# A change to a kernel

A Trainium2 kernel in Tile for eight cores. Each change is traced through the code before it is run; then its result is given, and at the end why.

## The inputs

From the reference program:

~~~python
D_MODEL = 1024
BATCH = 1
SEQ = 256
DEPTH = 2
GRID_W = 64
CTX_LEN = 256
HEAD_DIM = 64
D_MIX = D_MODEL
CONV_CH = D_MIX // 4
NA_HEADS = (3 * D_MIX // 8) // HEAD_DIM
NA_DIM = NA_HEADS * HEAD_DIM
SW_HEADS = (D_MIX - CONV_CH - NA_DIM) // HEAD_DIM
SW_KV_HEADS = 2
SW_DIM = SW_HEADS * HEAD_DIM
SW_KV_DIM = SW_KV_HEADS * HEAD_DIM
CONV_WIDTH = 3
NA_WIN_R = 8
NA_WIN_C = 16
NA_QB = 16
NA_KB = NA_QB + NA_WIN_C
SW_RADIUS = 128
SW_BLOCK = 128
ROPE_THETA = 10000.0
D_FF = 2816
N_EXPERTS = 8
TOP_K = 2
D_FF_EXPERT = 3584
N_DENSE = (DEPTH + 1) // 2
N_MOE = DEPTH // 2
EPS = 1e-6
NEG_INF = -1e30
Q_SPLITS = [CONV_CH, 2 * CONV_CH, 3 * CONV_CH, 3 * CONV_CH + NA_DIM]
KV_OFF = 3 * CONV_CH + NA_DIM + SW_DIM
KV_SPLITS = [NA_DIM, 2 * NA_DIM, 2 * NA_DIM + SW_KV_DIM]
KV_WIDTH = 2 * NA_DIM + 2 * SW_KV_DIM
D_IN = KV_OFF + KV_WIDTH
kernel_name = "hybrid_ctxprefix_conv_natten_swa_moe"
_drawn_inputs = setup_float32
def setup_float32(seed: int = 0) -> dict:
    key = jax.random.key(0)
    ks = iter(jax.random.split(key, 24))
    def nrm(shape, scale):
        return jax.random.normal(next(ks), shape, jnp.float32) * scale
    return {
        'x': nrm((BATCH, SEQ, D_MODEL), 1.0),
        'c': nrm((BATCH, D_MODEL), 1.0),
        'ctx': nrm((BATCH, CTX_LEN, D_MODEL), 1.0),
        'c_ctx': nrm((D_MODEL,), 1.0),
        'w_ada': nrm((DEPTH, D_MODEL, 6 * D_MODEL), 0.5 * D_MODEL ** -0.5),
        'b_ada': nrm((DEPTH, 6 * D_MODEL), 0.02),
        'g_norm1': 1.0 + nrm((DEPTH, D_MODEL), 0.02),
        'g_norm2': 1.0 + nrm((DEPTH, D_MODEL), 0.02),
        'w_in': nrm((DEPTH, D_MODEL, D_IN), D_MODEL ** -0.5),
        'conv_w': nrm((DEPTH, CONV_WIDTH, CONV_CH), CONV_WIDTH ** -0.5),
        'na_rpb': nrm((DEPTH, NA_HEADS, 2 * NA_WIN_R - 1, 2 * NA_WIN_C - 1), 0.1),
        'sw_sink': nrm((DEPTH, SW_HEADS), 0.5),
        'g_mix': 1.0 + nrm((DEPTH, D_MIX), 0.02),
        'w_out': nrm((DEPTH, D_MIX, D_MODEL), D_MIX ** -0.5),
        'ffn_w_gate': nrm((N_DENSE, D_MODEL, D_FF), D_MODEL ** -0.5),
        'ffn_w_up': nrm((N_DENSE, D_MODEL, D_FF), D_MODEL ** -0.5),
        'ffn_w_down': nrm((N_DENSE, D_FF, D_MODEL), D_FF ** -0.5),
        'w_router': nrm((N_MOE, D_MODEL, N_EXPERTS), D_MODEL ** -0.5),
        'moe_w_gate': nrm((N_MOE, N_EXPERTS, D_MODEL, D_FF_EXPERT), D_MODEL ** -0.5),
        'moe_w_up': nrm((N_MOE, N_EXPERTS, D_MODEL, D_FF_EXPERT), D_MODEL ** -0.5),
        'moe_w_down': nrm((N_MOE, N_EXPERTS, D_FF_EXPERT, D_MODEL), D_FF_EXPERT ** -0.5),
        'g_final': 1.0 + nrm((D_MODEL,), 0.02),
    }
def setup_float32(seed=0):
    import zlib
    import numpy as np
    out = dict(_drawn_inputs(seed))
    spreads = {}
    factors = {'g_norm1': 3.727,
     'g_norm2': 3.225,
     'na_rpb': 8.0,
     'sw_sink': 8.0,
     'g_mix': 4.162,
     'g_final': 2.737}
    for name, (base, spread) in spreads.items():
        noise = np.random.default_rng([zlib.crc32(name.encode()), seed]).standard_normal(out[name].shape)
        drawn = base * np.exp(spread * noise) if base else spread * noise
        out[name] = __import__('jax').numpy.asarray(drawn.astype(out[name].dtype))
    for name, factor in factors.items():
        out[name] = (out[name] * factor).astype(out[name].dtype)
    return out
def setup_inputs():
    return {k: jnp.asarray(v).astype(jnp.bfloat16) for k, v in setup_float32(0).items()}
~~~

## The kernel

This version passes the check below. Parts that the changes do not touch are left out, as marked.

~~~python
import numpy as np
import ml_dtypes
import concourse.bass as bass
from concourse import mybir
from contextlib import ExitStack
BF = mybir.dt.bfloat16
F16 = mybir.dt.float16
F32 = mybir.dt.float32
I16 = mybir.dt.int16
I32 = mybir.dt.int32
U32 = mybir.dt.uint32
ALU = mybir.AluOpType
# ... lines 13 to 43 left out
def _tables():
# ... lines 45 to 47 left out
    col = (t % 64).astype(np.float32)[:, None] * inv
    tab = np.zeros((2, 128, 516), np.float32)
    tab[0, :, 0:256] = 1.0
    for d in range(128):
        h, i = (d % 64) // 32, d % 16
        ang = (row if h == 0 else col)[:, i]
# ... lines 54 to 76 left out
def kernel(tc, ins, outs):
    nc = tc.nc
    V, S, G, T, Q = nc.vector, nc.scalar, nc.gpsimd, nc.tensor, nc.sync
# ... lines 80 to 84 left out
    with ExitStack() as es:
        cp = es.enter_context(tc.sbuf_pool(name="const", bufs=1))
        wk = es.enter_context(tc.sbuf_pool(name="work", bufs=2))
# ... lines 88 to 90 left out
        es.enter_context(tc.manual_schedule(engines={ET.PE, ET.DVE, ET.Activation, ET.SP}))
# ... lines 92 to 95 left out
        def pst():
            return ps("t", 2)
# ... lines 98 to 112 left out
        def bulk(dst, src, cost=None):
# ... lines 114 to 123 left out
            chunks.append((dma, size))
# ... lines 125 to 129 left out
        S.dma_start(out=ccb[:, 1:2], in_=ins["c_ctx"][:].unsqueeze(1))
# ... lines 131 to 137 left out
        identb, rev, tri, rot = (pk[:, 128 * i:128 * i + 128] for i in range(4))
        rows1 = cp.tile([96, 128], BF, name="rows1")
        S.dma_start(out=rows1[:], in_=ins["b_ada"].rearrange("l (b c) -> (l b) c", c=128))
        rows2 = cp.tile([40, 128], BF, name="rows2")
        S.dma_start(out=rows2[0:16, :], in_=ins["g_norm1"].rearrange("l (b c) -> (l b) c", c=128))
        S.dma_start(out=rows2[16:32, :], in_=ins["g_norm2"].rearrange("l (b c) -> (l b) c", c=128))
        S.dma_start(out=rows2[32:40, :], in_=ins["g_final"].rearrange("(b c) -> b c", c=128))
# ... lines 145 to 156 left out
        rcv_all = wk.tile([128, 2, 8, 256], F16, name="rcv_all", tag="rcv", bufs=1)
# ... lines 158 to 163 left out
        ucv = [cp.tile([32, 258], F16, name=f"ucv{st}") for st in range(2)]
# ... lines 165 to 175 left out
        s1 = (1 - s).with_bounds(min_val=0, max_val=1)
        cex = cp.tile([128, 2], F32, name="cex")
        S.activation(cex[:], ccb[:], ACT.Exp, scale=-1.0)
        V.tensor_scalar_add(cex[:], cex[:], 1.0)
        V.reciprocal(cex[:], cex[:])
        cact = cp.tile([128, 2], F16, name="cact")
        V.tensor_tensor(out=cact[:], in0=cex[:], in1=ccb[:], op=ALU.mult)
# ... lines 183 to 186 left out
        def load_rpb(l, eng, after=None):
            for u, (h, blk) in enumerate(((hA, s), (hA, s1), (hB, s))):
                f = wk.tile([128, 4, 64], BF, name=f"rpf{l}{u}", tag=f"rpf{l}{u}", bufs=1)
                h6 = (h - a * 6).with_bounds(min_val=0, max_val=5)
                off = (h6 * 465 + (6 - 2 * blk) * 31).with_bounds(min_val=0, max_val=5 * 465 + 6 * 31)
# ... lines 192 to 200 left out
        WQ, WK, WC, WV = 0, 128, 256, 352
        def load_win(l):
            w = win[l] = big([128, 8, 480], BF, f"win{l}")
            src = ins["w_in"][l].rearrange("(k p) c -> p k c", p=128)
            def ld(lo, n, off, mx):
                off = off.with_bounds(min_val=0, max_val=mx)
# ... lines 207 to 231 left out
        Q.dma_start(out=mask2[:], in_=d_mask[bass.ds((a * 2 + s).with_bounds(min_val=0, max_val=3), 1)].rearrange("o p (u t) -> p (o u) t", u=2))
        next(w0)
        n_coll = [0]
        def gather(dst, src, rearrange=False):
            n_coll[0] += 1
            with tc.high_priority(), tc.collective(replica_groups=RG, shared_outs=[dst], sems=1, stream=f"s{n_coll[0]}") as cc:
                (r,) = cc.sems
                if rearrange:
                    inc = cc.remote_dma_broadcast_einops(dst, src, remote_sem=r, rearrange="R p S f -> S p R f")
                else:
                    inc = cc.remote_dma_broadcast_einops(dst, src, remote_sem=r, repeat="R p f -> S p R f")
                cc.wait_inc(r, inc, acquire=[dst])
        ada = [cp.tile([128, 48, 2], F32, name=f"ada{l}") for l in range(2)]
# ... lines 245 to 256 left out
        def ada_recv(l, lo, hi, dst):
            n = hi - lo
            if lo or l:
# ... lines 260 to 263 left out
                G.tensor_tensor(out=ada[l][:, lo:hi, :], in0=t[:, 0, :].rearrange("p (n t) -> p n t", t=2),
# ... lines 265 to 268 left out
            V.tensor_tensor(out=ada[l][:, lo:hi, :], in0=red[:],
# ... lines 270 to 282 left out
        for i, h in ((0, hA), (1, hB)):
            G.dma_start(out=sinkb[:, i, :], in_=ins["sw_sink"][:, bass.ds((h - a * 6).with_bounds(min_val=0, max_val=5), 1)].rearrange("l o -> o l").partition_broadcast(128))
        for i, h in ((0, hA), (1, hB)):
            G.dma_start(out=gmb[64 * i:64 * i + 64, :], in_=ins["g_mix"][:, bass.ds((256 + h * 64).with_bounds(min_val=256, max_val=960), 64)].rearrange("l c -> c l"))
# ... lines 287 to 292 left out
        G.tensor_scalar(nsink[:], in0=sinkb[:], scalar1=fsk, scalar2=osk, op0=ALU.mult, op1=ALU.add)
        G.tensor_scalar_mul(nsink[:], nsink[:], -1.0)
        dcw = cp.tile([32, 2, 3, 32], BF, name="dcw")
        for l in range(2):
            for w in range(3):
                G.tensor_scalar(dcw[:, l, w, :], in0=identb[0:32, 0:32], scalar1=cwf[:, l, w:w + 1], scalar2=None, op0=ALU.mult)
# ... lines 299 to 302 left out
        ident = cp.tile([128, 128], F16, name="ident")
# ... lines 304 to 311 left out
        def rstd(mean, n, nm, pool=False):
# ... lines 313 to 316 left out
            else:
                ln = wk.tile([128, n], F32, name="ln" + nm, tag="rst_l", bufs=3)
                S.activation(ln[:], mean, ACT.Ln)
                S.activation(r[:], ln[:], ACT.Exp, scale=-0.5)
            return r
        def sumsq_v(st):
            V.tensor_tensor_reduce(out=junk2, in0=xt[st][:, 0, :], in1=xt[st][:, 0, :], scale=1.0 / 1024, scalar=0.0, op0=ALU.mult, op1=ALU.add, accum_out=ssx[:, st, 0:1])
        def sumsq_s(st):
            S.activation(junk, xt[st][:, 1, :], ACT.Square, scale=1.0 / 32, accum_out=ssx[:, st, 1:2])
        def first_diag(st, between=None):
# ... lines 327 to 330 left out
            d = wk.tile([128, 2, 2, 128], F16, name="fdg", tag="PT", bufs=2)
# ... lines 332 to 336 left out
            for t in range(2):
                V.scalar_tensor_tensor(d[:, t, 1, :], in0=ident[:], scalar=r[:, t:t + 1], in1=d[:, t, 0, :], op0=ALU.mult, op1=ALU.subtract)
# ... lines 339 to 345 left out
        def modulate_first(st, on_act=(1, 3, 5, 7)):
            yi = wk.tile([128, 8, 260], I16, name="yfirst", tag=f"yall{st}", bufs=1)
            y = yi[:].bitcast(F16)
            for k in range(8):
                src = xTp[st][k // 2][:, (k % 2) * 256:(k % 2) * 256 + 256]
                if k in on_act:
                    S.activation(y[:, k, 0:256], src, ACT.Identity, scale=aall[:, k, st:st + 1], bias=ada[0][:, k, st:st + 1])
                else:
                    V.tensor_scalar(y[:, k, 0:256], in0=src, scalar1=aall[:, k, st:st + 1], scalar2=ada[0][:, k, st:st + 1], op0=ALU.mult, op1=ALU.add)
            yy[st] = y
        def own_residual(st):
            pt = pst()
# ... lines 358 to 379 left out
        def norm_rows(st, hl):
            pt = pst()
# ... lines 382 to 384 left out
        def set_shift(l, j):
            t = shc[l, j] = cp.tile([128, 8, 2], F16, name=f"shc{l}{j}")
            G.tensor_copy(t[:], ada[l][:, 8 * j:8 * j + 8, :])
        def shift_cols(l, j, parts, name):
            pt = pst()
# ... lines 390 to 406 left out
        bias = {}
        for u in range(3):
            bias[0, u] = bias[1, u] = bias_pad[u]
        def make_bias(l, units=(0, 1, 2)):
            for u in units:
                half = u % 2
                pt = pst()
                T.matmul(pt[:, 0:256], lhsT=rev, rhs=rpf[l, u][:].rearrange("p r c -> p (r c)"), start=True, stop=True)
                V.scalar_tensor_tensor(bias[l, u][:, 0:256], in0=pt[:, 0:256], scalar=f8, in1=mask2[:, half, :], op0=ALU.mult, op1=ALU.add)
        kT = {}
        vv = {}
        def kv_tiles(l):
            kT[l] = wk.tile([128, 512], F16, name=f"kT{l}", tag="kT", bufs=1)
            vv[l] = wk.tile([128, 4, 128], F16, name=f"vv{l}", tag="vv", bufs=1)
# ... lines 421 to 431 left out
        def put_v(l, st, pv):
            if l == 0:
                S.copy(vv[l][:, 2 * st:2 * st + 2, :], pv[:, 0:256].rearrange("p (t c) -> p t c", t=2))
            else:
                for t in range(2):
                    V.scalar_tensor_tensor(vv[l][:, 2 * st + t, :], in0=pv[:, t * 128:(t + 1) * 128], scalar=rcol[st][:, t:t + 1], in1=bc["v"][:, st, :], op0=ALU.mult, op1=ALU.add)
        def rope_in(l, pt):
            q16 = wk.tile([128, 256], F16, name="q16", tag="q16", bufs=2)
            if l == 0:
                S.copy(q16[:], pt[:, 0:256])
            else:
                V.tensor_tensor(out=q16[:], in0=pt[:, 0:256], in1=Rb[0][:], op=ALU.mult)
            return q16
        def rope_rot(q16):
            pr = pst()
            T.matmul(pr[:, 0:256], lhsT=rot, rhs=q16[:], start=True, stop=True)
            return pr
        def rope_sum(q16, pr, outs_, cols=None):
            t1 = wk.tile([128, 256], F32, name="rt1", tag="rt1", bufs=1)
            t2 = wk.tile([128, 256], F32, name="rt2", tag="rt2", bufs=1)
            if cols is None:
                V.tensor_tensor(out=t1[:], in0=q16[:], in1=cos, op=ALU.mult)
                V.tensor_tensor(out=t2[:], in0=pr[:, 0:256], in1=sin, op=ALU.mult)
            else:
                V.scalar_tensor_tensor(t1[:], in0=q16[:], scalar=cols[0], in1=cos, op0=ALU.add, op1=ALU.mult)
                V.scalar_tensor_tensor(t2[:], in0=pr[:, 0:256], scalar=cols[1], in1=sin, op0=ALU.add, op1=ALU.mult)
            for dst, sl in outs_:
                V.tensor_tensor(out=dst, in0=t1[:, sl], in1=t2[:, sl], op=ALU.add)
        def q_tile(st):
            return wk.tile([128, 256], F16, name="qo", tag=f"qo{st}", bufs=1)
        def q_outs(qo):
            return [(qo[:, i * 128:(i + 1) * 128], bass.ds((blk * 128).with_bounds(min_val=0, max_val=128), 128)) for i, blk in ((0, s), (1, s1))]
        def conv_in(l, st, pc):
# ... lines 465 to 468 left out
            if l:
                h = wk.tile([32, 256], F32, name="cvh", tag="cvy1", bufs=1)
                S.copy(h[:], pc[0:32, 0:256])
                for t_, i in ((e[:, 0, :], 2), (h[:], 0), (e[:, 1, :], 1)):
                    G.tensor_tensor(out=t_, in0=t_, in1=Rb[st][0:32, :], op=ALU.mult)
                    G.tensor_scalar(t_, in0=t_, scalar1=bc["c"][:, i, st:st + 1], scalar2=None, op0=ALU.add)
                G.tensor_tensor(out=u[:, 1:257], in0=h[:], in1=e[:, 0, :], op=ALU.mult)
            else:
                h = wk.tile([32, 256], F32, name="cvh", tag="cvy1", bufs=1)
                S.copy(h[:], pc[0:32, 0:256])
                G.tensor_tensor(out=u[:, 1:257], in0=h[:], in1=e[:, 0, :], op=ALU.mult)
            return pc, u, e
        def conv_taps(l, st, pc, u, e):
# ... lines 482 to 485 left out
            V.tensor_tensor(out=y[:], in0=pc[0:32, 256:512], in1=e[:, 1, :], op=ALU.mult)
# ... lines 487 to 490 left out
        def conv_square(y):
            sq = wk.tile([32, 256], BF, name="cvsq", tag="cvsq", bufs=1)
            S.activation(sq[:], y[:], ACT.Square, scale=1.0 / 16)
# ... lines 494 to 501 left out
        def mixer(l, st, qo, conv, fill):
# ... lines 503 to 507 left out
            pay = payi[:].bitcast(F16)
            po = pss()
            rows = [slice(64, 128) if u == 2 else slice(0, 64) for u in range(3)]
            qc = [slice(128, 256) if u == 1 else slice(0, 128) for u in range(3)]
            pS, P, rs, PT, d = {}, {}, {}, {}, {}
            def scores(u):
                pS[u] = pS[0][:, 256:512] if st == 1 and u == 1 else mm()
                T.matmul(pS[u][:, 0:W], lhsT=qo[rows[u], qc[u]], rhs=kT[l][rows[u], k0:k0 + W], start=True, stop=True)
            def soft(u):
                negm = wk.tile([128, 1], F32, name="negm", tag="negm", bufs=4)
                V.tensor_tensor_reduce(out=spt[u][:, c0:512], in0=pS[u][:, 0:W], in1=bias[l, u] if st == 0 else zb[:, 0:256],
                                       scale=-0.125, scalar=nsink[:, u // 2, l:l + 1], op0=ALU.add, op1=ALU.min, accum_out=negm[:])
                P[u] = wk.tile([128, 516], F16, name="P", tag="P", bufs=3)
                rs[u] = wk.tile([128, 1], F32, name="rs", tag="rs", bufs=4)
                S.activation(P[u][:, 0:W + 1], spt[u][:, c0:513], ACT.Exp, bias=negm[:], scale=-1.0, accum_out=rs[u][:])
            def diag(u):
                ri = wk.tile([128, 1], F32, name="ri", tag="ri", bufs=4)
                V.reciprocal(ri[:], rs[u][:])
                d[u] = wk.tile([128, 128], F16, name="dg", tag="dg", bufs=3)
                V.tensor_scalar_mul(d[u][:], ident[:], ri[:])
            def turn(u, copy=S.copy):
                pT = pst()
                for kt in range(nk):
                    T.matmul(pT[:, kt * 128:(kt + 1) * 128], lhsT=P[u][:, kt * 128:(kt + 1) * 128], rhs=d[u][:], start=True, stop=True)
                if st == 0 and u == 2:
                    PT[u] = wk.tile([128, 768], F32, name="PTR", tag="R", bufs=1)[:, 0:256].bitcast(F16)
                else:
                    PT[u] = wk.tile([128, 512], F16, name="PT", tag="PT", bufs=2)
                copy(PT[u][:, 0:W], pT[:, 0:W])
            def values(u):
                out_ = po2 if u == 2 else po
                for kt in range(nk):
                    T.matmul(out_[rows[u], qc[u]], lhsT=vv[l][:, (kt if st == 0 else 2 + kt), rows[u]], rhs=PT[u][:, kt * 128:(kt + 1) * 128], start=kt == 0, stop=kt == nk - 1)
# ... lines 541 to 581 left out
            S.activation(sq[0:64, :], po[0:64, 0:256], ACT.Square, scale=384 ** -0.5)
# ... lines 583 to 587 left out
            psm = pst()
# ... lines 589 to 591 left out
            S.activation(sq[64:128, 0:128], po2[64:128, 0:128], ACT.Square, scale=384 ** -0.5)
# ... lines 593 to 620 left out
        def own_ada(l, j0, j1):
            G.tensor_copy(adao[l][:, j0:j1, :],
                          ada[l][:].rearrange("p (j f) t -> p j f t", j=6)[:, j0:j1, bass.ds(pid, 1), :].rearrange("p j o t -> p j (o t)"))
        def a_own(l, j, gi, name):
            t = cp.tile([128, 2], F32, name=name)
            G.tensor_scalar(t[:], in0=adao[l][:, j, :], scalar1=1.0, scalar2=gcol[:, gi:gi + 1], op0=ALU.add, op1=ALU.mult)
            return t
        def outproj(l, st, mx, warm=0):
# ... lines 629 to 634 left out
            m16 = mx.bitcast(F16)
# ... lines 636 to 643 left out
            res.append(pc[:, 0:256])
            dummy(warm)
            R = wk.tile([128, 768], F32, name="R", tag="R", bufs=1)
            g1 = adao[l][:, 2, st:st + 1]
            def spread():
                p1 = pst()
                bcast(hl, range(4), p1)
                p2 = pst()
                bcast(hl, range(4, 6), p2)
                for i in range(3):
                    src = (p1, p2)[i // 2][:, 256 * (i % 2):256 * (i % 2) + 256]
                    if l and i == 0:
                        V.tensor_scalar(R[:, 0:256], in0=src, scalar1=g1, scalar2=None, op0=ALU.mult)
                    elif l:
                        S.mul(R[:, 256 * i:256 * i + 256], src, g1)
                    else:
                        S.copy(R[:, 256 * i:256 * i + 256], src)
            spread()
            for g in range(2):
                po = (pst if g and (l or st) else mm)()[:, 0:256]
# ... lines 664 to 669 left out
                res.append(po)
                dummy(warm)
            yield
            om = wk.tile([128, 3, 256], F32, name="om", tag="snd0", bufs=1)
            m_ = [om[:, i, :] for i in range(3)]
            for i in range(2):
                V.tensor_tensor(out=m_[i], in0=res[i], in1=R[:, 256 * i:256 * i + 256], op=ALU.mult)
# ... lines 677 to 680 left out
            V.tensor_tensor(out=m_[2], in0=res[2], in1=R[:, 512:768], op=ALU.mult)
# ... lines 682 to 684 left out
            else:
                V.scalar_tensor_tensor(xres[st][:], in0=m_[2], scalar=g1, in1=xres[st][:], op0=ALU.mult, op1=ALU.add)
            yield
        def send_norm(st, acol):
            yi = wk.tile([128, 260], I16, name="ysrc", tag=f"ysrc{st}", bufs=1)
            y = yi[:].bitcast(F16)
            sq = wk.tile([128, 256], BF, name="xsq", tag="xsq", bufs=1)
            S.activation(sq[:], xres[st][:], ACT.Square, scale=1.0 / 32)
            V.tensor_scalar_mul(y[:, 0:256], xres[st][:], acol)
            pt = pst()
# ... lines 695 to 699 left out
            yy[st] = yai[:].bitcast(F16)
# ... lines 701 to 713 left out
        class Ffn:
            def __init__(self, st, hl):
                self.st, self.hl = st, hl
                self.act = ffn_tmp[:, 1536 + 384 * st:1920 + 384 * st].bitcast(F16).rearrange("p (m t) -> p m t", m=3)
            def gate_up(self, m):
# ... lines 719 to 729 left out
                R = Rb[st]
                g_, e_, u_ = (ffn_tmp[:, 512 * i + 256 * (turn[0] % 2):512 * i + 256 * (turn[0] % 2) + 256] for i in range(3))
                turn[0] += 1
                V.tensor_tensor(out=g_[0:M, :], in0=pg[0:M, 0:256], in1=R[0:M, :], op=ALU.mult)
                S.activation(e_[0:M, :], g_[0:M, :], ACT.Silu, bias=cols[0:M, ig, st:st + 1])
                V.tensor_tensor(out=u_[0:M, :], in0=pu[0:M, 0:256], in1=R[0:M, :], op=ALU.mult)
                yield
                V.scalar_tensor_tensor(self.act[0:M, m, :], in0=u_[0:M, :], scalar=cols[0:M, iu, st:st + 1], in1=e_[0:M, :], op0=ALU.add, op1=ALU.mult)
                yield
            def down(self):
                st = self.st
                snd = wk.tile([128, 8, 256], F16, name="snd", tag=f"snd{st}", bufs=1)
# ... lines 742 to 759 left out
            def reduce(self):
# ... lines 761 to 764 left out
                V.scalar_tensor_tensor(xres[st][:], in0=pa[:, 0:256], scalar=adao[0][:, 5, st:st + 1], in1=xres[st][:], op0=ALU.mult, op1=ALU.add)
        moec = cp.tile([128, 928], I16, name="moec")
        iota0 = moec[:, 0:512].bitcast(F16)
        iota1 = moec[:, 512:768].bitcast(BF)
        onesq = moec[:, 768:896].bitcast(BF)
# ... lines 770 to 779 left out
        def load_piece(q):
            e, j = divmod(q, 3)
            if j < 2:
                gu = piece_tile(q, [128, 4, 896], f"gu{j}")
                for c0, nm in ((0, "moe_w_gate"), (448, "moe_w_up")):
                    src = ins[nm][0, e].rearrange("(k p) f -> p k f", p=128)
                    for h in range(2):
                        bulk(gu[:, 2 * h:2 * h + 2, c0:c0 + 448], src[:, 4 * j + 2 * h:4 * j + 2 * h + 2, :])
                ew[e, j] = gu
            else:
                wd = piece_tile(q, [128, 3, 1024], "wd")
                src = ins["moe_w_down"][0, e]
                if e < NT:
                    load_w3(e)
                for m in range(3):
                    bulk(wd[:, m, :], src[64 + 128 * m:192 + 128 * m, :])
                ew[e, 2] = wd
        def load_pieces(q0, q1):
            for q in range(q0, min(q1, 24)):
                load_piece(q)
        def small(shape, nm, dt=F32):
            return wk.tile(shape, dt, name=nm, tag=nm, bufs=1)
        class Route:
            pass
        route = Route()
        def route_prep():
            route.hl = split(ada[1][:, 24:32, 0], 8, "sh")
            a21 = a_own(1, 4, 3, "a21")[:, 0:1]
            da = cp.tile([128, 136], F32, name="da")
            V.tensor_scalar_mul(da[:, 0:128], identf[:], a21)
            V.tensor_scalar_mul(da[:, 128:136], wrt[:, bass.ds(pid, 1), :].rearrange("p o e -> p (o e)"), a21)
            route.da = da
            route.shr = cp.tile([128, 1024], F16, name="shr")
        def route_rows(hf, pt):
            bcast(route.hl, range(4 * hf, 4 * hf + 4), pt)
            S.copy(route.shr[:, 512 * hf:512 * hf + 512], pt[:])
        def route_consts():
            hl = route.hl
            pt = pst()
            for k in range(8):
                for h in range(2):
                    T.matmul(pt[:, 0:8], lhsT=hl[:, h, k:k + 1].to_broadcast([128, 128]), rhs=wrt[:, k, :], start=k == 0 and h == 0, stop=k == 7 and h == 1)
            route.sw = cp.tile([128, 8], F32, name="swr")
            V.tensor_copy(route.sw[:], pt[:, 0:8])
        def route_land():
            dgf = cp.tile([128, 128], F32, name="dgf")
            V.tensor_scalar_mul(dgf[:], identf[:], gcol[:, 4:5])
            route.dgf = dgf
        def send_tok(diag, extra, nm):
            w = 1 + extra
            pi = wk.tile([128, 256 + 4 * w], I16, name="tsrc" + nm, tag="ysrc0", bufs=1)
            y = pi[:].bitcast(F16)
            sq = wk.tile([128, 256], BF, name="xsq", tag="xsq", bufs=1)
            S.activation(sq[:], xres[0][:], ACT.Square, scale=1.0 / 32)
            pts = [mm(), mm()]
            for t in range(2):
                T.matmul(pts[t][:, 0:128 + extra], lhsT=xres[0][:, t * 128:(t + 1) * 128], rhs=diag, start=True, stop=True)
            for t in range(2):
                T.matmul(pts[t][:, 128 + extra:129 + extra], lhsT=sq[:, t * 128:(t + 1) * 128], rhs=onesb[:], start=True, stop=True)
            for t in range(2):
                if t:
                    S.copy(y[:, t * 128:(t + 1) * 128], pts[t][:, 0:128])
                else:
                    V.tensor_copy(y[:, t * 128:(t + 1) * 128], pts[t][:, 0:128])
                o_ = 256 + 2 * w * t
                if extra:
                    V.tensor_copy(pi[:, o_:o_ + 2 * extra].bitcast(F32), pts[t][:, 128:128 + extra])
                V.tensor_scalar_add(pi[:, o_ + 2 * extra:o_ + 2 * w].bitcast(F32), pts[t][:, 128 + extra:129 + extra], EPS / 8)
            ya = wk.tile([128, 8, 256 + 4 * w], I16, name="tall" + nm, tag="yall0", bufs=1)
            gather(ya[:], pi[:])
            st = small([128, 2, w], "tst" + nm)
            V.tensor_reduce(st[:].rearrange("p t w -> p (t w)"), ya[:, :, 256:256 + 4 * w].bitcast(F32).rearrange("p r c -> p c r"), axis=AX.X, op=ALU.add)
            R = rstd(st[:, :, extra], 2, nm, pool=True)
            return ya[:].bitcast(F16), st, R
        ohs = {}
        def one_hot(e):
            ohs[e] = wk.tile([128, 2, 256], BF, name="oh", tag="P", bufs=3)
            for t in range(2):
                V.tensor_scalar(ohs[e][:, t, :], in0=iota1, scalar1=route.lp[:, t, e:e + 1], scalar2=None, op0=ALU.is_equal)
        def receive_tokens():
# ... lines 860 to 871 stand in the diff
            V.tensor_tensor(out=L[:], in0=st[:, :, 0:8], in1=R[:].unsqueeze(2).to_broadcast([128, 2, 8]), op=ALU.mult)
# ... lines 873 to 878 stand in the diff
            ixf = small([128, 2, 2], "ixf")
# ... lines 880 to 914 stand in the diff
            V.tensor_scalar(g[:, 1, :], in0=route.ex[:], scalar1=0.5, scalar2=0.5, op0=ALU.mult, op1=ALU.add)
            V.tensor_scalar(g[:, 0, :], in0=route.ex[:], scalar1=-0.5, scalar2=0.5, op0=ALU.mult, op1=ALU.add)
        def slots():
            g = route.g
            ap_ = small([128, 2, 8], "apos")
            V.scalar_tensor_tensor(ap_[:], in0=route.lp[:], scalar=-1.0, in1=route.base[:].unsqueeze(1).to_broadcast([128, 2, 8]), op0=ALU.add, op1=ALU.add)
            sj = small([128, 2, 2], "sj")
            for j, e_ in ((0, route.e1), (1, route.e2)):
                m_ = small([128, 2, 8], f"sjm{j}")
                V.tensor_tensor(out=m_[:], in0=ap_[:], in1=e_[:], op=ALU.mult)
                V.tensor_reduce(sj[:, j, :], m_[:], axis=AX.X, op=ALU.add)
            route.sg = wk.tile([128, 4, 256], F16, name="sg", tag="mx0", bufs=1)
            route.gt = [wk.tile([128, 512], F16, name="gtm", tag="PT", bufs=2) for _ in range(2)]
            gu_ = wk.tile([128, 512], F16, name="gtu", tag="R", bufs=1)
            for t, gt in enumerate(route.gt):
                G.tensor_scalar(gt[:], in0=iota0, scalar1=sj[:, 0, t:t + 1], scalar2=g[:, 0, t:t + 1], op0=ALU.is_equal, op1=ALU.mult)
                G.tensor_scalar(gu_[:], in0=iota0, scalar1=sj[:, 1, t:t + 1], scalar2=g[:, 1, t:t + 1], op0=ALU.is_equal, op1=ALU.mult)
                G.tensor_tensor(out=gt[:], in0=gt[:], in1=gu_[:], op=ALU.add)
        def combine(j):
            pt = pst()
            for t in range(2):
                T.matmul(pt[:, t * 128:(t + 1) * 128], lhsT=route.gt[t][:, j * 128:(j + 1) * 128], rhs=ident[:], start=True, stop=True)
            V.tensor_copy(route.sg[:, j, :], pt[:, 0:256])
        banks = []
        def expert_banks():
            for i in range(6):
                b_ = mm() if i < 4 else pss() if i == 4 else wbank
                T.matmul(b_[:], lhsT=zb[:, 0:128], rhs=zb[:], start=True, stop=True)
                banks.append(b_)
        def experts():
            PE_, AC_, DV_ = mybir.EngineType.PE, mybir.EngineType.Activation, mybir.EngineType.DVE
            why = "a count of tokens of one expert, at most all 256 of them"
            whyb = "a sum of counts, at most the 512 slots"
            lb = route.lb
            ysl = lb[:, 0:6144].bitcast(F16).rearrange("p (f c) -> p f c", f=8)
            act2 = [lb[:, 6144 + 1024 * i:7168 + 1024 * i].bitcast(BF).rearrange("p (m c) -> p m c", m=4) for i in range(2)]
            sact = [lb[:, 8192 + 1024 * i:9216 + 1024 * i].bitcast(F16).rearrange("p (m c) -> p m c", m=4) for i in range(2)]
            hgs = [wk.tile([128, 8, 256], BF, name=f"hg{i}", tag=("yall1", "snd1")[i], bufs=1) for i in range(2)]
# ... lines 953 to 966 stand in the diff
                oh, hg = ohs[e], hgs[e % 2]
                for k2 in part:
                    P = pst()[:].rearrange("p (a c) -> p a c", a=2)
# ... lines 970 to 977 stand in the diff
                hg, act, s_ = hgs[e % 2], act2[e % 2], sact[e % 2]
                Ps = [b_[:].rearrange("p (a c) -> p a c", a=2) for b_ in banks[0:4]]
                where = [(0, 0), (0, 1), (1, 0), (1, 1), (2, 0), (2, 1), (3, 0)]
                for u, (bk, half) in enumerate(where):
                    for k in range(8):
                        T.matmul(Ps[bk][:, half, :].shape_from_register(r1), lhsT=gu[k // 4][:, k % 4, u * 128:u * 128 + 128], rhs=hg[:, k, :].shape_from_register(r1), start=k == 0, stop=k == 7)
                    between(u)
                    if u == 1:
                        S.activation(s_[64:128, 0:2, :].shape_from_register(a2), Ps[0][0:64].shape_from_register(a2), ACT.Silu)
                        S.activation(s_[0:64, 1:3, :].shape_from_register(a2), Ps[0][64:128].shape_from_register(a2), ACT.Silu)
                    if u == 3:
                        S.activation(s_[64:128, 2:4, :].shape_from_register(a2), Ps[1][0:64].shape_from_register(a2), ACT.Silu)
                        S.activation(s_[0:64, 3, :].shape_from_register(a1), Ps[1][64:128, 0, :].shape_from_register(a1), ACT.Silu)
                        V.tensor_tensor(out=act[0:64, 3, :], in0=Ps[1][64:128, 1, :], in1=s_[64:128, 0, :], op=ALU.mult)
                    if u == 5:
                        V.tensor_tensor(out=act[:, 0:2, :], in0=Ps[2], in1=s_[:, 1:3, :], op=ALU.mult)
                    if u == 6:
                        V.tensor_tensor(out=act[:, 2, :], in0=Ps[3][:, 0, :], in1=s_[:, 3, :], op=ALU.mult)
            def down(e, part):
                r1, a1, a2, base = regs[e]
                wd, w3 = ew[e, 2], wd3[e % NT]
                act = act2[e % 2]
                for f2 in part:
                    P = banks[4 + f2 % 2][:].rearrange("p (a c) -> p a c", a=2)
                    for ff in range(2):
                        f = 2 * f2 + ff
                        for i, m in enumerate((3, 0, 1, 2)):
                            w_ = (w3[:] if m == 3 else wd[:, m, :])[:, f * 128:(f + 1) * 128]
                            T.matmul(P[:, ff, :].shape_from_register(r1), lhsT=w_, rhs=act[:, m, :].shape_from_register(r1), start=i == 0, stop=i == 3)
                    dst = ysl[:, 2 * f2:2 * f2 + 2, bass.ds(base, 256)]
                    if f2 % 2:
                        S.copy(dst, P)
                    else:
                        V.tensor_copy(dst, P)
            def send(h):
                if h == 0:
                    both = wk.tile([128, 2, 8, 256], F16, name="mrcv", tag="rcv", bufs=1)
                    rcv.extend(both[:, i] for i in range(2))
# ... lines 1016 to 1023 stand in the diff
                        down(e - 1, (0, 1))
                    if e == 7 and u == 4:
                        down(6, (2, 3))
                gate_up(e, between)
                if e < 7:
                    gather_e(e + 1, (0, 1))
                    if e:
                        down(e - 1, (2,))
                    gather_e(e + 1, (2, 3))
                    if e:
                        down(e - 1, (3,))
                if e > 0 and e - 1 + NT < 8:
                    load_w3(e - 1 + NT)
                load_pieces(NP + 2 * e, NP + 2 * e + 2)
                if e < 6:
                    prep(e + 2)
                    one_hot(e + 2)
                if e == 0:
                    slots()
                if 3 <= e < 7:
                    combine(e - 3)
                if e == 7:
                    send(0)
            down(7, range(4))
            send(1)
        def finish():
            ysum = wk.tile([128, 4, 128], F16, name="ysum", tag="oacc", bufs=1)
            for h in range(2):
                pt = pst()
                for jj in range(2):
                    for r in range(8):
                        T.matmul(pt[:, jj * 128:(jj + 1) * 128], lhsT=route.rcv[h][:, r, jj * 128:(jj + 1) * 128], rhs=ident[:], start=r == 0, stop=r == 7)
                V.tensor_copy(ysum[:, 2 * h:2 * h + 2, :].rearrange("p j f -> p (j f)"), pt[:, 0:256])
            pa = pst()
            for j in range(4):
                T.matmul(pa[:, 0:256], lhsT=ysum[:, j, :], rhs=route.sg[:, j, :], start=j == 0, stop=j == 3)
            V.scalar_tensor_tensor(xres[0][:], in0=pa[:, 0:256], scalar=adao[1][:, 5, 0:1], in1=xres[0][:], op0=ALU.mult, op1=ALU.add)
            ya, _, R = send_tok(route.dgf[:], 0, "f")
            ob = wk.tile([128, 2, 8, 128], BF, name="ob", tag="snd1", bufs=1)
            for t in range(2):
                V.tensor_scalar_mul(ob[:, t], ya[:, :, t * 128:(t + 1) * 128], R[:, t:t + 1])
                Q.dma_start(out=out[0, t * 128:(t + 1) * 128, :], in_=ob[:, t].rearrange("p r c -> p (r c)"))
        def filler(*work):
            todo = list(work)
            def fill(n=1):
                for _ in range(n):
                    if todo:
                        todo.pop(0)()
            fill.rest = lambda: fill(len(todo))
            return fill
        def nothing(n=1):
            pass
        kv_tiles(0)
        dummy(4)
        bps = pst()
        T.matmul(bps[:, 0:96], lhsT=rows1[:], rhs=identb[0:96, 0:96], start=True, stop=True)
        bps2 = pst()
        T.matmul(bps2[:, 0:40], lhsT=rows2[:], rhs=identb[0:40, 0:40], start=True, stop=True)
        sumsq_s(0)
        sumsq_v(0)
        V.tensor_copy(ident[:], identb)
        V.tensor_copy(badaT[:], bps[:, 0:96])
        V.tensor_copy(colsT[:], bps2[:, 0:40])
        d = first_diag(0)
        dummy(3)
        transposes(0, d)
        ada_recv(0, 0, 16, d00)
        V.scalar_tensor_tensor(aall[:], in0=ada[0][:, 8:16, :], scalar=1.0, in1=colsT[:, 0:8].unsqueeze(2).to_broadcast([128, 8, 2]), op0=ALU.add, op1=ALU.mult)
        modulate_first(0)
        pk_ = proj(0, 0, WK, 128)
        sumsq_s(1)
        sumsq_v(1)
        qk = rope_in(0, pk_)
        pq_ = proj(0, 0, WQ, 128)
        qq_ = rope_in(0, pq_)
        prk = rope_rot(qk)
        make_bias(0, (0,))
        d = first_diag(1, lambda: make_bias(0, (1,)))
        rope_sum(qk, prk, [(kT[0][:, 0:256], slice(0, 256))])
        prq = rope_rot(qq_)
# ... lines 1104 to 1125 left out
        def ctx_q():
            pq = proj(0, 1, WQ, 128)
            hold["q"] = q_tile(1)
            for dst, sl in q_outs(hold["q"]):
                V.tensor_copy(dst, pq[:, sl])
# ... lines 1131 to 1141 left out
        gate.append(hold["adasrc"])
# ... lines 1143 to 1162 left out
        def mix_cols():
# ... lines 1164 to 1169 left out
            pt = pst()
# ... lines 1171 to 1209 left out
        gate.append(hold["paid"])
# ... lines 1211 to 1224 left out
        a1 = ada1()
# ... lines 1226 to 1239 left out
        next(a1)
        next(a1)
        next(a1)
# ... lines 1243 to 1273 left out
        gate.append(hold["downed"])
# ... lines 1275 to 1300 left out
        route_rows(1, pst())
# ... lines 1302 to 1306 left out
        V.tensor_tensor(out=kc32[:], in0=pkc[:, 0:256], in1=Rb[1][:], op=ALU.mult)
# ... lines 1308 to 1310 left out
        gate.append(hold["ysent"])
# ... lines 1312 to 1314 left out
        gate.append(hold["paid"])
# ... lines 1316 to 1326 left out
        route.ya, route.st, route.R = send_tok(route.da[:], 8, "m")
# ... lines 1328 to 1332 left out
~~~

## The check

Each version is built for the chip and then run in the instruction-level simulator with its race detector on. The run must end, and the outputs must be finite and agree with the reference within bounds. A version can fail by a data race, a semaphore race, a deadlock, NaN or inf, wrong values, a read of memory that it has not written, or a refusal by the build. The simulator fills memory that was never written with NaN and refuses most reads of bytes that still belong to an earlier tile. Tile gives a tile its slot at its first write; tiles of one tag take their slots in the order in which the code first writes them, while other ready work may be reordered; a deadlock over slots is found when the kernel is built.

## Change 1, to the kernel above

~~~diff
--- before.py
+++ after.py
@@ -860,12 +860,6 @@
             ya, st, R = route.ya, route.st, route.R
             lb = route.lb = wk.tile([128, 10240], I16, name="lb", tag="la", bufs=1)
             G.memset(lb[:], 0)
-            h2f = lb[:, 6144:8192].bitcast(F16).rearrange("p (t r c) -> p t r c", t=2, r=8)
-            h2t = wk.tile([128, 2, 8, 128], BF, name="h2t", tag="snd0", bufs=1)
-            for t in range(2):
-                S.activation(h2f[:, t], ya[:, :, t * 128:(t + 1) * 128], ACT.Copy, scale=R[:, t:t + 1])
-            def turn_tokens(t):
-                V.tensor_tensor(out=h2t[:, t], in0=h2f[:, t], in1=route.shr[:].rearrange("p (r c) -> p r c", c=128), op=ALU.add)
             L = small([128, 2, 8], "L")
             v8 = small([128, 2, 8], "v8")
             ix = small([128, 2, 8], "ix", U32)
@@ -873,6 +867,7 @@
             V.tensor_tensor(out=L[:], in0=L[:], in1=route.sw[:].unsqueeze(1).to_broadcast([128, 2, 8]), op=ALU.add)
             for t in range(2):
                 V.max(out=v8[:, t, :], in_=L[:, t, :])
+            for t in range(2):
                 V.max_index(ix[:, t, :], v8[:, t, :], L[:, t, :])
             d21 = small([128, 2], "d21")
             V.tensor_tensor(out=d21[:], in0=v8[:, :, 1], in1=v8[:, :, 0], op=ALU.subtract)
@@ -880,35 +875,45 @@
             V.tensor_copy(ixf[:], ix[:, :, 0:2])
             e1, e2 = small([128, 2, 8], "e1"), small([128, 2, 8], "e2")
             l1, l2 = small([128, 2, 8], "l1"), small([128, 2, 8], "l2")
-            sl = small([128, 2, 16], "sl", BF)
+            sl = small([128, 2, 8], "sl", BF)
+            sl2 = small([128, 2, 8], "sl2", BF)
             ib = [ixf[:, :, j:j + 1].to_broadcast([128, 2, 8]) for j in range(2)]
             V.tensor_tensor(out=e1[:], in0=iota8, in1=ib[0], op=ALU.is_equal)
             V.tensor_tensor(out=e2[:], in0=iota8, in1=ib[1], op=ALU.is_equal)
-            V.tensor_tensor(out=sl[:, :, 0:8], in0=e1[:], in1=e2[:], op=ALU.add)
+            V.tensor_tensor(out=sl[:], in0=e1[:], in1=e2[:], op=ALU.add)
+            pq = pst()
+            for t in range(2):
+                T.matmul(pq[:, 0:8], lhsT=onesq, rhs=sl[:, t, :], start=t == 0, stop=t == 1)
+            T.matmul(pq[:, 16:24], lhsT=tri, rhs=sl[:, 0, :], start=True, stop=True)
+            T.matmul(pq[:, 24:32], lhsT=onesq, rhs=sl[:, 0, :], start=True, stop=False)
+            T.matmul(pq[:, 24:32], lhsT=tri, rhs=sl[:, 1, :], start=False, stop=True)
             V.tensor_tensor(out=l1[:], in0=iota8, in1=ib[0], op=ALU.is_gt)
             V.tensor_tensor(out=l2[:], in0=iota8, in1=ib[1], op=ALU.is_gt)
-            V.tensor_tensor(out=sl[:, :, 8:16], in0=l1[:], in1=l2[:], op=ALU.add)
-            pq = pst()
-            for t in range(2):
-                T.matmul(pq[:, 0:16], lhsT=onesq, rhs=sl[:, t, :], start=t == 0, stop=t == 1)
-            T.matmul(pq[:, 16:24], lhsT=tri, rhs=sl[:, 0, 0:8], start=True, stop=True)
-            T.matmul(pq[:, 24:32], lhsT=onesq, rhs=sl[:, 0, 0:8], start=True, stop=False)
-            T.matmul(pq[:, 24:32], lhsT=tri, rhs=sl[:, 1, 0:8], start=False, stop=True)
+            V.tensor_tensor(out=sl2[:], in0=l1[:], in1=l2[:], op=ALU.add)
+            pb = banks[4]
+            for t in range(2):
+                T.matmul(pb[:, 0:8], lhsT=onesq, rhs=sl2[:, t, :], start=t == 0, stop=t == 1)
             cnt = small([1, 16], "cnt", I32)
-            turn_tokens(0)
             V.tensor_scalar(cnt[0:1, 0:8], in0=pq[0:1, 0:8], scalar1=1.0, scalar2=None, op0=ALU.max)
-            V.tensor_copy(cnt[0:1, 8:16], pq[0:1, 8:16])
             lp = small([128, 2, 8], "lp")
-            V.scalar_tensor_tensor(lp[:].rearrange("p t e -> p (t e)"), in0=pq[:, 16:32], scalar=1.0,
-                                   in1=sl[:, :, 0:8], op0=ALU.add, op1=ALU.mult)
+            V.scalar_tensor_tensor(lp[:], in0=pq[:, 16:32].rearrange("p (t e) -> p t e", t=2), scalar=1.0,
+                                   in1=sl[:], op0=ALU.add, op1=ALU.mult)
+            V.tensor_copy(cnt[0:1, 8:16], pb[0:1, 0:8])
             base = small([128, 8], "bs")
-            V.tensor_copy(base[:], pq[:, 8:16])
             route.cnt, route.lp, route.base, route.e1, route.e2 = cnt, lp, base, e1, e2
-            one_hot(0)
-            turn_tokens(1)
-            route.h2t = h2t
+            oh = wk.tile([128, 2, 256], BF, name="oh", tag="P", bufs=3)
+            for t in range(2):
+                V.tensor_scalar(oh[:, t, :], in0=iota1, scalar1=lp[:, t, 0:1], scalar2=R[:, t:t + 1], op0=ALU.is_equal, op1=ALU.mult)
+            ohs[0] = oh
+            V.tensor_copy(base[:], pb[:, 0:8])
             ex = route.ex = small([128, 2], "ex")
             S.activation(ex[:], d21[:], ACT.Tanh, scale=0.5)
+        def all_tokens():
+            h2f = route.lb[:, 6144:8192].bitcast(F16).rearrange("p (t r c) -> p t r c", t=2, r=8)
+            h2t = route.h2t = wk.tile([128, 2, 8, 128], BF, name="h2t", tag="snd0", bufs=1)
+            for t in range(2):
+                S.activation(h2f[:, t], route.ya[:, :, t * 128:(t + 1) * 128], ACT.Copy, scale=route.R[:, t:t + 1])
+                V.tensor_tensor(out=h2t[:, t], in0=h2f[:, t], in1=route.shr[:].rearrange("p (r c) -> p r c", c=128), op=ALU.add)
             gates()
         def gates():
             g = route.g = small([128, 2, 2], "gt")
@@ -953,14 +958,18 @@
             rcv = []
             route.rcv = rcv
             regs = {}
+            vreg = []
             def prep(e):
-                n = nc.values_load(route.cnt[0:1, e:e + 1], engines=[PE_, AC_], min_val=1, max_val=256, skip_runtime_bounds_check_because=why)
+                n = nc.values_load(route.cnt[0:1, e:e + 1], engines=[PE_, AC_, DV_] if e == 0 else [PE_, AC_], min_val=1, max_val=256, skip_runtime_bounds_check_because=why)
                 base = nc.values_load(route.cnt[0:1, 8 + e:9 + e], engines=[AC_, DV_], min_val=256 if e == 7 else 0, max_val=512, skip_runtime_bounds_check_because=whyb)
                 r1 = T.shape_register(e % 4)
                 T.move_shape([r1], [[(1, n)]])
                 a1, a2 = S.shape_register(2 * (e % 2)), S.shape_register(2 * (e % 2) + 1)
                 S.move_shape([a1], [[(1, n)]])
                 S.move_shape([a2], [[(1, n), (256, 2)]])
+                if e == 0:
+                    vreg.append(V.shape_register(0))
+                    V.move_shape(vreg, [[(1, n)]])
                 regs[e] = (r1, a1, a2, base)
             def gather_e(e, part):
                 r1, a1, a2, _ = regs[e]
@@ -970,8 +979,18 @@
                     for kk in range(2):
                         k = 2 * k2 + kk
                         for t in range(2):
-                            T.matmul(P[:, kk, :].shape_from_register(r1), lhsT=route.h2t[:, t, k, :], rhs=oh[:, t, :].shape_from_register(r1), start=t == 0, stop=t == 1)
-                    S.activation(hg[:, 2 * k2:2 * k2 + 2, :].shape_from_register(a2), P.shape_from_register(a2), ACT.Copy)
+                            rows = route.h2t[:, t, k, :] if e else route.ya[:, k, t * 128:(t + 1) * 128]
+                            T.matmul(P[:, kk, :].shape_from_register(r1), lhsT=rows, rhs=oh[:, t, :].shape_from_register(r1), start=t == 0, stop=t == 1)
+                    if e:
+                        S.activation(hg[:, 2 * k2:2 * k2 + 2, :].shape_from_register(a2), P.shape_from_register(a2), ACT.Copy)
+                        continue
+                    for kk in range(2):
+                        k = 2 * k2 + kk
+                        col = ada[1][:, 24 + k, 0:1]
+                        if k % 4 == 3:
+                            V.tensor_scalar(hg[:, k, :].shape_from_register(vreg[0]), in0=P[:, kk, :].shape_from_register(vreg[0]), scalar1=col, scalar2=None, op0=ALU.add)
+                        else:
+                            S.activation(hg[:, k, :].shape_from_register(a1), P[:, kk, :].shape_from_register(a1), ACT.Identity, bias=col)
             def gate_up(e, between):
                 r1, a1, a2, _ = regs[e]
                 gu = (ew[e, 0], ew[e, 1])
@@ -1016,8 +1035,9 @@
                 gather(rcv[h], ysl[:, :, 256 * h:256 * h + 256], rearrange=True)
             prep(0)
             prep(1)
+            gather_e(0, range(4))
             one_hot(1)
-            gather_e(0, range(4))
+            all_tokens()
             for e in range(8):
                 def between(u):
                     if e and u == (4 if e < 7 else 0):
~~~

### Trace

1. Hunks in order.
 - Hunk 1 removes `h2f`, `h2t` and `turn_tokens` from `receive_tokens` (tags "la" and "snd0").
 - Hunk 2 splits the `V.max` and `V.max_index` loop.
 - Hunk 3 splits `sl` into two [128,2,8] BF tiles, `sl` and `sl2`. It sends the base sums to `banks[4]` and builds `oh` for expert 0 scaled by `R`. It also moves the token rows and `gates()` into `all_tokens`.
 - Hunk 4 loads `n` on DVE too for e == 0 and adds Vector shape register 0.
 - Hunk 5 makes `gather_e(0)` read `route.ya` and add `ada[1][:, 24 + k, 0:1]`.
 - Hunk 6 orders `gather_e(0)`, `one_hot(1)`, `all_tokens()`.

2. Split max loop. `v8[:, 0]` and `v8[:, 1]` are both written before either index search. Each `V.max_index` names its own `v8` and `L` slice, so no state crosses. `ix` is complete before `ixf` reads it.

3. Counts. Old columns 0:8 of `pq` came from sl[:, :, 0:8] and columns 8:16 from the second half. The new `pq[:, 0:8]` gets onesq times `sl`, t=0 starting and t=1 stopping. Then `pq[:, 16:24]` starts and clears the bank's bits, but the 0:8 group is finished and its data stays. Columns 24:32 start, then accumulate with `start=False`, and no other start falls between the two, so the partial sum is kept. Columns 8:16 are now never written. Does anything read them? Reads are `pq[0:1, 0:8]` and `pq[:, 16:32]` only.

4. `lp`: `pq[:, 16:32].rearrange("p (t e) -> p t e", t=2)` is [128,2,8], matching `in1=sl[:]` and `lp[:]`. There is one PSUM input and one SBUF input, which VectorE allows. `sl` halves to 32 bytes and `sl2` takes 32, so storage does not grow materially.

5. `pb = banks[4]`. Is the list filled at this point? `expert_banks()` appends six banks, index 4 being `pss()`. Its call and that of `receive_tokens` lie in left-out lines, so their order cannot be closed from print. If filled, the zero matmul has written all 512 columns. The new group starts at t=0 and overwrites columns 0:8, stopping at t=1. Readers are `cnt[0:1, 8:16]` and `base[:]`, both VectorE and both in program order before `down(0)` writes the bank.

6. What stays in `banks[4]` columns 0:8? These are finite sums up to 512. `down(0, ...)` writes n columns of each half with start at i == 0 and copies all 256 to `ysl` at `base`. For n=1, columns 1:8 carry old sums to slots base+1 onward. Expert 1 has base equal to the real count of expert 0 and copies 256 columns over them. Each later expert does the same. For e=7, base plus count is 512, so junk lands at 512 and up. `ysl` has 6144/8 = 768 columns, and base 512 plus 256 fits. `send` takes columns 0:512 only, and the stale sums never leave.

7. Scaled one-hot: `scalar1=lp[:, t, 0:1], scalar2=R[:, t:t + 1]`. `lp` is F32. `R` comes from `rstd`; its allocation line is left out, but it served as an activation scale and multiplier before. Unselected tokens have `sl`=0, hence lp=0; does that match column 0? If iota1 started at 0 the old one-hot would have matched too, and the new one uses the same table and `lp`, so selection is identical to `one_hot`. Tag "P" gets its oh tiles in order 0, 1, 2, with three slots; oh 3 waits for expert 0's gather, which is earlier on PE.

8. Arithmetic of `gather_e(0)`. Old rows: ya·R + shr. Gathered now: sum over tokens of ya times onehot·R, plus the shift. `route.hl = split(ada[1][:, 24:32, 0], ...)` is the source of `shr`, and `bcast` over k gives feature k·128+c. `col` is partition c of chunk 24+k, stream 0: the same number. `ya` is [128, 8, 292] in F16, with `t*128:(t+1)*128` the feature columns of rank k and token tile t. For k=0, k=3 and k=7 with t=1 this reads columns 128:256, short of the statistics at 256. R rounded to BF costs at most about 0.2% on a token, close to the BF rounding `h2t` had.

9. Empty expert 0: n is clamped to 1, so slot 0 becomes the shift rather than zero. Its output lands in column base 0, and expert 1 has base 0 and overwrites it.

10. Operand rules. lhsT F16 against rhs BF: both are 2-byte; `modulate_first` already makes F16 activations while `win` is BF. The Vector form reads PSUM F32 and writes BF in SBUF with an F32 [P,1] scalar, which is legal. ACT Identity with a pointer bias from PSUM is legal, as in `modulate_first`. `V.shape_register(0)` is set by `V.move_shape(vreg, [[(1, n)]])` under e == 0 only, before `gather_e(0)`; the DVE load of `n` is in the engine list. No later write of that register exists in print. Whether the builder takes a shape register on this engine is not printed; the Trainium skill does not say.

11. Bank sharing in `gather_e(0)`. k2=0: k=0 and 1 on ACT. k2=1: k=2 on ACT, k=3 on DVE, both reading one bank. The Trainium skill's PSUM page makes two engines reading one bank and quadrant a collision, so an order is needed. These are ordinary Tile accesses to one tile, and Tile serializes same-bank pairs of two engines. k2=3 (k=6, 7) repeats it. `hg` writes are disjoint in k, and `gate_up(0)` reads only n columns, all written.

12. Slots. pst has two buffers: `pq` is read by DVE before the gather. P for k2=2 needs k2=0's reader, ACT, already queued. DVE's k=3 add waits on PE, which waits on `oh`, earlier on DVE. No cycle. `one_hot(1)` follows on DVE and needs only `lp`.

13. Moved rows. `all_tokens` writes `h2f` over lb 6144:8192 after the GpSimd memset. `act2[0]` (6144:7168) is first written by DVE in `gate_up(0)`, after DVE's own read of `h2f`, with Tile tracking the overlap. `h2t` is first written before `gather_e(1, ...)` reads it; `snd0` has no other printed user between. `gates()` sets `route.g` inside `all_tokens`, and `slots()` reads it later at e == 0. `ex` is written in `receive_tokens` before.

14. Lifetime of `ya`: PE and ACT now read it later. The next yall0 tile is "tallf" in `finish`, a remote destination. A peer sends it only after receiving this core's `send(1)` data, which follows `down(7)` and so all experts' gathers on PE. The ACT reads precede `h2t`, which those gathers consume. The collective declares it in `shared_outs`.

15. Weighing. No certain fault appears. The riskiest new access is `gather_e(0)` sharing a bank between ACT and DVE, closed by Tile's per-bank ordering. Left over are the unprinted order of `expert_banks` and Vector shape registers. The forecast is a pass.

Verdict before the run: it passes the check (chance of passing: 82 in 100).

### Result

The version passed the check.

## Why change 1 passed

A near version read memory that it had not written, or went out of bounds:

~~~text
concourse.bass_interp.WorkerFailure: Worker process crashed during simulation: 1 (exit code 1), 2 (exit code 1), 3 (exit code 1), 4 (exit code 1), 5 (exit code 1), 6 (exit code 1), 7 (exit code 1), 8 (exit code 1)
Worker 1 raised RuntimeError: Attempt to read data for psum tensor ps_t_2085 (id: 131) accessed memory that's potentially conflicting with
- ps_t_1787 (line 93, id: 112)
(The other workers' errors are in this exception's `raised`, and on stderr.)
~~~

From that version to this one:

~~~diff
--- before.py
+++ after.py
@@ -959,6 +959,7 @@
             route.rcv = rcv
             regs = {}
+            vreg = []
             def prep(e):
-                n = nc.values_load(route.cnt[0:1, e:e + 1], engines=[PE_, AC_], min_val=1, max_val=256, skip_runtime_bounds_check_because=why)
+                n = nc.values_load(route.cnt[0:1, e:e + 1], engines=[PE_, AC_, DV_] if e == 0 else [PE_, AC_], min_val=1, max_val=256, skip_runtime_bounds_check_because=why)
                 base = nc.values_load(route.cnt[0:1, 8 + e:9 + e], engines=[AC_, DV_], min_val=256 if e == 7 else 0, max_val=512, skip_runtime_bounds_check_because=whyb)
                 r1 = T.shape_register(e % 4)
@@ -967,4 +968,7 @@
                 S.move_shape([a1], [[(1, n)]])
                 S.move_shape([a2], [[(1, n), (256, 2)]])
+                if e == 0:
+                    vreg.append(V.shape_register(0))
+                    V.move_shape(vreg, [[(1, n)]])
                 regs[e] = (r1, a1, a2, base)
             def gather_e(e, part):
@@ -985,5 +989,5 @@
                         col = ada[1][:, 24 + k, 0:1]
                         if k % 4 == 3:
-                            V.tensor_scalar(hg[:, k, :], in0=P[:, kk, :], scalar1=col, scalar2=None, op0=ALU.add)
+                            V.tensor_scalar(hg[:, k, :].shape_from_register(vreg[0]), in0=P[:, kk, :].shape_from_register(vreg[0]), scalar1=col, scalar2=None, op0=ALU.add)
                         else:
                             S.activation(hg[:, k, :].shape_from_register(a1), P[:, kk, :].shape_from_register(a1), ACT.Identity, bias=col)
~~~

The weak spot is the VectorE add for k=3 and k=7 in `gather_e(0)`. The matmuls into `P` run under `shape_from_register(r1)`, so each half of the fresh `pst()` bank gets only its first n of 256 columns.

The near version read `in0=P[:, kk, :]`, all 256. Where n is below 256, columns n to 255 still hold an earlier tile's bytes. Its message says a read of psum tensor `ps_t_2085` met bytes of `ps_t_1787`. It names no instruction. The ACT reads already had `a1`, and of the reads of `P` only the Vector ones changed between the versions, so the reader is one of these two adds.

Here `V.move_shape(vreg, [[(1, n)]])` takes the same `n` as `r1`, with `DV_` added to the load, and both operands use `shape_from_register(vreg[0])`. The read then covers exactly what PE wrote.

The other full-width reads, such as `in0=Ps[2]` and `in0=Ps[3][:, 0, :]` in `gate_up` and `dst, P` in `down`, use `banks`. There `expert_banks` first writes whole banks with `T.matmul(b_[:], lhsT=zb[:, 0:128], rhs=zb[:], start=True, stop=True)`.

The deciding rule is the check's, shown by the message: the simulator refuses most reads of bytes that still belong to an earlier tile, and this VectorE read of PSUM is one of them.

On a chip. No chip run of this version is shown, and a pass in the simulator leaves that open.

The trace in hindsight. The forecast was right. Steps 10 and 11 came nearest: the first found `V.shape_register(0)` set before use, the second that "`gate_up(0)` reads only n columns, all written", which concerns `hg`. No step asked whether the Vector read of `P` stays within the n columns PE wrote, so the closest risk was left unnamed and step 15 ranked bank sharing above it. Step 5 rested on the left-out call of `expert_banks`, and step 10 left Vector shape registers open. The pass settles both for build and simulator. The size of `R` in step 7 rested on a left-out allocation.

To carry over. When a read of a PSUM tile filled at a register-held width moves to another engine, check that the new read carries a shape register loaded from the same count, or that the whole bank was written first through that same tile.
